# A change to a kernel

A Trainium2 kernel in Tile. Each change is traced through the code before it is run; then its result is given, and at the end why.

## The inputs

From the reference program:

~~~python
D_MODEL = 1024
BATCH = 1
SEQ = 1024
DEPTH = 1
N_HEADS = 16
HEAD_DIM = 64
ATTN_WIDTH = N_HEADS * HEAD_DIM
KV_LATENT = 128
IDX_HEADS = 8
IDX_DIM = 64
TOPK_MAX = 256
Q_BLOCK = 128
RNN_WIDTH = 1024
RNN_BLOCKS = 16
RNN_BLOCK_DIM = RNN_WIDTH // RNN_BLOCKS
CONV_WIDTH = 4
LRU_C = 8.0
NORM_EPS = 1e-6
SPLITS = (ATTN_WIDTH, KV_LATENT, IDX_HEADS * IDX_DIM, IDX_DIM, IDX_HEADS, ATTN_WIDTH, RNN_WIDTH, RNN_WIDTH, 2 * D_MODEL)
IN_WIDTH = sum(SPLITS)
kernel_name = 'hybrid_dsa_rglru_gated_block'
_drawn_inputs = setup_inputs
def setup_inputs(seed: int = 0) -> dict:
    key = jax.random.key(seed)
    ks = jax.random.split(key, 24)
    f32 = jnp.float32
    def nrm(k, shape, scale):
        return jax.random.normal(k, shape, f32) * scale
    u = jax.random.uniform(ks[20], (DEPTH, RNN_WIDTH), f32, minval=0.9, maxval=0.999)
    return {
        'x': jax.random.normal(ks[0], (BATCH, SEQ, D_MODEL), f32),
        'norm_gain': 1.0 + nrm(ks[1], (DEPTH, D_MODEL), 0.01),
        'w_in': nrm(ks[2], (DEPTH, D_MODEL, IN_WIDTH), D_MODEL ** -0.5),
        'b_merge': nrm(ks[3], (DEPTH, 2 * D_MODEL), 0.01),
        'kv_norm_gain': 1.0 + nrm(ks[4], (DEPTH, KV_LATENT), 0.01),
        'w_uk': nrm(ks[5], (DEPTH, N_HEADS, KV_LATENT, HEAD_DIM), KV_LATENT ** -0.5),
        'w_uv': nrm(ks[6], (DEPTH, N_HEADS, KV_LATENT, HEAD_DIM), KV_LATENT ** -0.5),
        'idx_ln_gain': 1.0 + nrm(ks[7], (DEPTH, IDX_DIM), 0.01),
        'idx_ln_bias': nrm(ks[8], (DEPTH, IDX_DIM), 0.01),
        'w_attn_proj': nrm(ks[9], (DEPTH, ATTN_WIDTH, D_MODEL), ATTN_WIDTH ** -0.5),
        'conv_w': nrm(ks[10], (DEPTH, CONV_WIDTH, RNN_WIDTH), CONV_WIDTH ** -0.5),
        'conv_b': nrm(ks[11], (DEPTH, RNN_WIDTH), 0.01),
        'w_rg_a': nrm(ks[12], (DEPTH, RNN_BLOCKS, RNN_BLOCK_DIM, RNN_BLOCK_DIM), RNN_BLOCK_DIM ** -0.5),
        'b_rg_a': nrm(ks[13], (DEPTH, RNN_WIDTH), 0.01),
        'w_rg_x': nrm(ks[14], (DEPTH, RNN_BLOCKS, RNN_BLOCK_DIM, RNN_BLOCK_DIM), RNN_BLOCK_DIM ** -0.5),
        'b_rg_x': nrm(ks[15], (DEPTH, RNN_WIDTH), 0.01),
        'lru_lambda': jnp.log(u) - jnp.log1p(-u),
        'w_rnn_proj': nrm(ks[16], (DEPTH, RNN_WIDTH, D_MODEL), RNN_WIDTH ** -0.5),
        'w_out': nrm(ks[17], (DEPTH, D_MODEL, D_MODEL), D_MODEL ** -0.5),
        'final_norm_gain': 1.0 + nrm(ks[18], (D_MODEL,), 0.01),
    }
def setup_inputs(seed=0):
    import zlib
    import numpy as np
    out = dict(_drawn_inputs(seed))
    spreads = {}
    factors = {'norm_gain': 3.038,
     'b_merge': 25.393,
     'kv_norm_gain': 8.0,
     'idx_ln_gain': 4.535,
     'idx_ln_bias': 6.169,
     'conv_b': 8.0,
     'b_rg_a': 64.0,
     'b_rg_x': 64.0,
     'final_norm_gain': 33.701}
    for name, (base, spread) in spreads.items():
        noise = np.random.default_rng([zlib.crc32(name.encode()), seed]).standard_normal(out[name].shape)
        drawn = base * np.exp(spread * noise) if base else spread * noise
        out[name] = __import__('jax').numpy.asarray(drawn.astype(out[name].dtype))
    for name, factor in factors.items():
        out[name] = (out[name] * factor).astype(out[name].dtype)
    return out
~~~

## The kernel

This version passes the check below. Parts that the changes do not touch are left out, as marked.

~~~python
from contextlib import ExitStack
import concourse.bass as bass
import concourse.tile as tile
from concourse import mybir
from concourse._compat import with_exitstack
from concourse.masks import make_identity
F32 = mybir.dt.float32
F32R = mybir.dt.float32r
BF16 = mybir.dt.bfloat16
I32 = mybir.dt.int32
AF = mybir.ActivationFunctionType
ALU = mybir.AluOpType
AX = mybir.AxisListType
PSUM = bass.MemoryType.PSUM
P = 128
S = 1024
D = 1024
KT = D // P
NB = S // P
HEADS = 16
HD = 64
IH = 8
TOPK = 256
B0 = TOPK // P
EPS = 1e-6
BIG = 2.0 ** 100
NEG = -3.0e38
SLOPES = [2.0 ** (-(h + 1) / 2.0) for h in range(HEADS)]
G_QIDX, G_MA, G_XR, G_GR, G_MR, G_Q, G_GA = 0, 4, 12, 20, 28, 36, 44
V_BM, V_CW, V_CB, V_BA, V_BX, V_LAM, V_KVG, V_LNG, V_LNB, V_N = 0, 16, 48, 56, 64, 72, 80, 81, 82, 83
def off(b):
    return P * b * (b + 1) // 2
def chunks(n, w=512):
    return [(c, min(w, n - c)) for c in range(0, n, w)]
@with_exitstack
def hybrid_kernel(ctx: ExitStack, tc: tile.TileContext, x, w_b, w_a, w_ap, w_rp, w_o, vecs,
                  gain_in, gain_out, w_uk, w_uv, w_rg, out):
    nc = tc.nc
    pool = lambda name, bufs=1, **k: ctx.enter_context(tc.tile_pool(name=name, bufs=bufs, **k))
    base = pool("base")
    wp = pool("wp", 2)
    ps = pool("ps", 2, space=PSUM)
    def zt(name):
        return ps.tile([P, 512], F32, tag="z", name=name, bufs=3)
    def lt(name):
        return ps.tile([P, 512], F32, tag="l", name=name, bufs=2)
    def tt(name):
        return ps.tile([P, 512], F32, tag="t", name=name, bufs=2)
    def ot(name):
        return ps.tile([P, 512], F32, tag="o", name=name, bufs=1)
    ident = base.tile([P, P], F32, name="ident")
    make_identity(nc, ident)
    vec = base.tile([P, V_N], F32, name="vec")
    nc.sync.dma_start(vec, vecs)
    u_r = [tc.dram_tile([P, S], F32, name=f"u_r{c}") for c in range(8)]
    u_a = [tc.dram_tile([P, S], F32, name=f"u_a{c}") for c in range(8)]
    ga_d = [tc.dram_tile([P, S], F32, name=f"ga_d{c}") for c in range(8)]
    mr_d = [tc.dram_tile([P, S], F32, name=f"mr_d{c}") for c in range(8)]
    def split(hi, lo, raw, eng=None):
        nc.scalar.activation(hi, raw, AF.Copy)
        (eng or nc.gpsimd).tensor_tensor(out=lo, in0=raw, in1=hi.bitcast(F32), op=ALU.subtract)
    def load_w(src, name):
        raw = wp.tile([P, 1024], F32, tag="wraw", name=f"wraw_{name}")
        nc.sync.dma_start(raw, src)
        hi = wp.tile([P, 1024], F32R, tag="whi", name=f"whi_{name}")
        lo = wp.tile([P, 1024], F32R, tag="wlo", name=f"wlo_{name}")
        split(hi, lo, raw)
        return hi, lo
    def three(acc, pairs):
        n = len(pairs)
        for k, (ah, al, bh, bl) in enumerate(pairs):
            nc.tensor.matmul(acc, ah, bh, start=(k == 0), stop=False)
            nc.tensor.matmul(acc, ah, bl, start=False, stop=False)
            nc.tensor.matmul(acc, al, bh, start=False, stop=(k == n - 1))
    def proj(w, rhs, name, cols=((0, 512), (512, 512))):
        hi, lo = w
        rh, rl = rhs
        for c0, n in cols:
            acc = zt(f"z_{name}_{c0}")
            three(acc[:, :n], [(hi[:, k * P:(k + 1) * P], lo[:, k * P:(k + 1) * P],
                                rh[:, k, c0:c0 + n], rl[:, k, c0:c0 + n]) for k in range(KT)])
            yield c0, n, acc[:, :n]
    def rsqrt_mean(pl, ss, n, cnt, tag):
        v = pl.tile([P, n], F32, name=f"v_{tag}", tag=f"v_{tag[:2]}")
        y = pl.tile([P, n], F32, name=f"y_{tag}", tag=f"y_{tag[:2]}")
        t = pl.tile([P, n], F32, name=f"t_{tag}", tag=f"t_{tag[:2]}")
        nc.vector.tensor_scalar(v, ss, 1.0 / cnt, EPS, op0=ALU.mult, op1=ALU.add)
        nc.scalar.activation(t, v, AF.Sqrt)
        nc.vector.reciprocal(y, t)
        nc.vector.tensor_tensor(out=t, in0=y, in1=y, op=ALU.mult)
        nc.vector.tensor_tensor(out=t, in0=t, in1=v, op=ALU.mult)
        nc.vector.tensor_scalar(t, t, -0.5, 1.5, op0=ALU.mult, op1=ALU.add)
        nc.vector.tensor_tensor(out=y, in0=y, in1=t, op=ALU.mult)
        return y
    sp8 = base.tile([P, 8], F32, name="sp8")
    nsp8 = base.tile([P, 8], F32, name="nsp8")
    with tc.tile_pool(name="spp", bufs=1) as spp:
        lam = vec[:, V_LAM:V_LAM + 8]
        nl = spp.tile([P, 8], F32, name="nl")
        ab = spp.tile([P, 8], F32, name="ab")
        e = spp.tile([P, 8], F32, name="e")
        z = spp.tile([P, 8], F32, name="z")
        z2 = spp.tile([P, 8], F32, name="z2")
        h = spp.tile([P, 8], F32, name="h")
        nc.vector.tensor_scalar(nl, lam, -1.0, None, op0=ALU.mult)
        nc.vector.tensor_tensor(out=ab, in0=nl, in1=lam, op=ALU.max)
        nc.scalar.activation(e, ab, AF.Exp, scale=-1.0)
# ... lines 108 to 120 left out
    with ExitStack() as p12:
        xnp = p12.enter_context(tc.tile_pool(name="xnp", bufs=1))
        xh = xnp.tile([P, KT, S], F32R, tag="xh", name="xh")
        xl = xnp.tile([P, KT, S], F32R, tag="xl", name="xl")
        cnh = xnp.tile([P, S], F32R, name="cnh")
        cnl = xnp.tile([P, S], F32R, name="cnl")
        sc = xnp.tile([P, off(NB)], F32, tag="sc", name="sc")
        with tc.tile_pool(name="xprep", bufs=3) as xp:
            gin = xp.tile([P, D], F32, name="gin", bufs=1)
            nc.sync.dma_start(gin, gain_in.partition_broadcast(P))
            for i in range(NB):
                xt = xp.tile([P, D], F32, tag="xt", name=f"xt{i}")
                nc.sync.dma_start(xt, x[i * P:(i + 1) * P, :])
                xn = xp.tile([P, D], F32, tag="xn", name=f"xn{i}", bufs=2)
                ss = xp.tile([P, 1], F32, tag="ss", name=f"ss{i}")
# ... lines 136 to 148 left out
        xhl = (xh, xl)
        with ExitStack() as p1:
            ip = p1.enter_context(tc.tile_pool(name="ip", bufs=1))
            kih = ip.tile([P, S], F32R, name="kih")
            kil = ip.tile([P, S], F32R, name="kil")
            wi = ip.tile([P, NB, IH], F32, name="wi")
            T0 = B0 * P
            qi = [ip.tile([P, S - T0], F32R, name=f"qi{j}") for j in range(IH)]
            with tc.tile_pool(name="ap_", bufs=1) as ap:
                araw = ap.tile([P, KT * 200], F32, name="araw")
                nc.sync.dma_start(araw, w_a)
                ah = ap.tile([P, KT, 200], F32R, name="ah")
                al = ap.tile([P, KT, 200], F32R, name="al")
                split(ah.rearrange("p k n -> p (k n)"), al.rearrange("p k n -> p (k n)"), araw)
                za = ap.tile([P, NB, 200], F32, name="za")
# ... lines 164 to 170 left out
                mu = ap.tile([P, NB], F32, name="mu")
                nc.vector.tensor_reduce(mu, kz, axis=AX.X, op=ALU.add)
                nc.vector.tensor_scalar(mu, mu, 1.0 / HD, None, op0=ALU.mult)
                kc = ap.tile([P, NB, HD], F32, name="kc")
                nc.vector.tensor_tensor(out=kc, in0=kz, in1=mu[:, :, None].to_broadcast([P, NB, HD]),
                                        op=ALU.subtract)
                sq = ap.tile([P, NB, P], F32, name="sq")
                nc.scalar.activation(sq[:, :, :HD], kc, AF.Square)
                kss = ap.tile([P, NB], F32, name="kss")
                nc.vector.tensor_reduce(kss, sq[:, :, :HD], axis=AX.X, op=ALU.add)
                kr = rsqrt_mean(ap, kss, NB, HD, "k")
                kd = ap.tile([P, NB, 2, HD], F32, name="kd")
# ... lines 183 to 185 left out
                kf = ap.tile([P, 512], F32, name="kf")
# ... lines 187 to 199 left out
                css = ap.tile([P, NB], F32, name="css")
                nc.vector.tensor_reduce(css, sq, axis=AX.X, op=ALU.add)
                cr = rsqrt_mean(ap, css, NB, P, "c")
                cn = ap.tile([P, NB, P], F32, name="cn")
# ... lines 204 to 214 left out
            rp = p1.enter_context(tc.tile_pool(name="rp", bufs=4))
            for g in range(IH // 2):
# ... lines 217 to 227 left out
                for j in (2 * g, 2 * g + 1):
                    for b in range(B0, NB):
                        L = P * (b + 1)
                        s = sc[:, off(b):off(b) + L]
                        t0 = (b - B0) * P
                        r = rp.tile([P, S], F32, tag="r", name=f"r{b}_{j}")
# ... lines 234 to 244 left out
            for b in range(NB):
                L = P * (b + 1)
# ... lines 247 to 253 left out
        def recurrence(rn, fill):
            rgr = [rn.tile([P, 2, P], F32, name=f"rgr{e}", bufs=1) for e in range(2)]
            for e in range(2):
                nc.gpsimd.memset(rgr[e], 0.0)
            for g in range(4):
                st = []
                for c in (2 * g, 2 * g + 1):
                    T = lambda nm, dt=F32, w=S: rn.tile([P, w], dt, tag=nm, name=f"{nm}{c}")
# ... lines 262 to 266 left out
                    rgh = rn.tile([P, 2, P], F32R, tag="rgh", name=f"rgh{c}")
                    rgl = rn.tile([P, 2, P], F32R, tag="rgl", name=f"rgl{c}")
# ... lines 269 to 279 left out
                    xch = rn.tile([P, S], F32R, tag="xch", name=f"xch{c}", bufs=1)
                    xcl = rn.tile([P, S], F32R, tag="xcl", name=f"xcl{c}", bufs=1)
# ... lines 282 to 300 left out
                for c, r, ig, sg in st:
                    a = rn.tile([P, S], F32, tag="a", name=f"a{c}")
                    sq = rn.tile([P, S], F32, tag="sq", name=f"sq{c}")
# ... lines 304 to 314 left out
        def topk(kp, kp2):
            nb = NB - B0
            SL = lambda b: sc[:, off(b):off(b) + P * (b + 1)]
            junk = kp.tile([P, S], BF16, name="junk")
            cnt = kp.tile([P, nb], F32, name="cnt")
            thr = kp.tile([P, nb], I32, name="thr")
            fail = kp.tile([P, nb], I32, name="fail")
            def count(thr_of, op):
                for b in range(B0, NB):
                    nc.vector.tensor_scalar(junk[:, :P * (b + 1)], SL(b), thr_of(b - B0), None, op0=op,
                                            op1=ALU.add, accum_out=cnt[:, b - B0:b - B0 + 1])
            count(lambda i: 0.0, ALU.is_ge)
            nc.vector.tensor_scalar(fail, cnt, TOPK - 0.5, -1.0, op0=ALU.is_lt, op1=ALU.mult)
            nc.vector.tensor_scalar(thr, fail, 1 << 30, None, op0=ALU.bitwise_xor)
            thf = thr.bitcast(F32)
            for k in range(30, -1, -1):
                count(lambda i: thf[:, i:i + 1], ALU.is_ge)
                nc.vector.tensor_scalar(fail, cnt, TOPK - 0.5, float(2 ** k), op0=ALU.is_lt, op1=ALU.mult)
                if k:
                    nc.vector.scalar_tensor_tensor(thr, fail, 1 << (k - 1), thr, op0=ALU.bitwise_xor,
                                                   op1=ALU.bitwise_xor)
                else:
                    nc.vector.tensor_tensor(out=thr, in0=thr, in1=fail, op=ALU.bitwise_xor)
            count(lambda i: thf[:, i:i + 1], ALU.is_gt)
            need = kp.tile([P, nb], F32, name="need")
            nc.vector.tensor_scalar(need, cnt, -BIG, TOPK * BIG, op0=ALU.mult, op1=ALU.add)
            ones = kp.tile([P, 1], F32, name="ones")
            nc.gpsimd.memset(ones, 1.0)
            for b in range(B0, NB):
                L = P * (b + 1)
                i = b - B0
                s = SL(b)
                th = thf[:, i:i + 1]
                eq = kp2.tile([P, S], F32, tag="eq", name=f"eq{b}")[:, :L]
                pre = kp2.tile([P, S], F32, tag="pre", name=f"pre{b}")[:, :L]
                dist = kp2.tile([P, S], F32, tag="dist", name=f"dist{b}")[:, :L]
                nc.gpsimd.iota(dist, pattern=[[-1, L]], base=b * P, channel_multiplier=1,
                               allow_small_or_imprecise_dtypes=True)
                nc.vector.tensor_scalar(eq, s, th, BIG, op0=ALU.is_equal, op1=ALU.mult)
                nc.vector.tensor_tensor_scan(pre, ones.to_broadcast([P, L]), eq, 0.0, op0=ALU.mult, op1=ALU.add)
                nc.vector.scalar_tensor_tensor(eq, pre, need[:, i:i + 1], eq, op0=ALU.is_gt, op1=ALU.mult)
                nc.vector.tensor_scalar(s, s, th, BIG, op0=ALU.is_lt, op1=ALU.mult)
                nc.vector.tensor_tensor(out=s, in0=s, in1=eq, op=ALU.add)
                nc.gpsimd.tensor_tensor(out=s, in0=s, in1=dist, op=ALU.add)
        with ExitStack() as p3a:
            kp = p3a.enter_context(tc.tile_pool(name="kp", bufs=1))
            grp = p3a.enter_context(tc.tile_pool(name="grp", bufs=3))
            gr = {}
            def merge_r(n):
                g = gr[n] = grp.tile([P, S], F32, tag="gr", name=f"grm{n}")
                w = load_w(w_b[G_MR + n], f"mr{n}")
                for c0, m, acc in proj(w, xhl, f"mr{n}"):
                    nc.scalar.activation(g[:, c0:c0 + m], acc, AF.Sigmoid,
                                         bias=vec[:, V_BM + 8 + n:V_BM + 9 + n])
            def merge_a(n):
                g = grp.tile([P, S], F32, tag="gr", name=f"ga{n}")
                w = load_w(w_b[G_MA + n], f"ma{n}")
                for c0, m, acc in proj(w, xhl, f"ma{n}"):
                    nc.scalar.activation(g[:, c0:c0 + m], acc, AF.Sigmoid, bias=vec[:, V_BM + n:V_BM + n + 1])
                nc.sync.dma_start(ga_d[n], g)
            with tc.tile_pool(name="rn", bufs=2) as rn:
# ... lines 376 to 378 left out
            urp = p3a.enter_context(tc.tile_pool(name="urp", bufs=1))
            kp2 = p3a.enter_context(tc.tile_pool(name="kp2", bufs=1))
            urh = urp.tile([P, KT, S], F32R, name="urh")
            url = urp.tile([P, KT, S], F32R, name="url")
            for c in range(8):
                raw = wp.tile([P, S], F32, tag="wraw", name=f"ur{c}")
                nc.sync.dma_start(raw, u_r[c])
                split(urh[:, c], url[:, c], raw, nc.vector)
# ... lines 387 to 395 left out
        with tc.tile_pool(name="at", bufs=2) as at:
            vts, qts, kss, uks, os_, sgs = {}, {}, {}, {}, {}, {}
            def values(hp):
                ur = at.tile([P, 2, 2, HD], F32, tag="ur", bufs=1, name=f"uraw{hp}")
                nc.sync.dma_start(ur[:, 0], w_uk[:, 2 * hp:2 * hp + 2])
                nc.sync.dma_start(ur[:, 1], w_uv[:, 2 * hp:2 * hp + 2])
                ukh = at.tile([P, 2, 2, HD], F32R, tag="ukh", bufs=1, name=f"ukh{hp}")
                ukl = at.tile([P, 2, 2, HD], F32R, tag="ukl", bufs=1, name=f"ukl{hp}")
                for e in range(2):
                    split(ukh[:, :, e], ukl[:, :, e], ur[:, 0])
                uks[hp] = (ukh, ukl)
                uvh = at.tile([P, P], F32R, tag="uvh", bufs=1, name=f"uvh{hp}")
                uvl = at.tile([P, P], F32R, tag="uvl", bufs=1, name=f"uvl{hp}")
                split(uvh, uvl, ur[:, 1].rearrange("p h d -> p (h d)"))
                vt = [at.tile([P, NB, P], F32R, tag="vt", name=f"vt{hp}_{e}", bufs=4) for e in range(2)]
                for g in range(2):
                    acc = zt(f"v{hp}_{g}")
                    for i in range(4):
                        s0 = (4 * g + i) * P
                        three(acc[:, i * P:(i + 1) * P], [(cnh[:, s0:s0 + P], cnl[:, s0:s0 + P], uvh, uvl)])
                    av = acc.rearrange("p (i n) -> p i n", i=4)
                    for e in range(2):
                        a, b = e * HD, (1 - e) * HD
                        hi = vt[e][:, 4 * g:4 * g + 4, a:a + HD]
                        nc.scalar.activation(hi, av[:, :, e * HD:(e + 1) * HD], AF.Copy)
                        nc.vector.tensor_tensor(out=vt[e][:, 4 * g:4 * g + 4, b:b + HD],
                                                in0=av[:, :, e * HD:(e + 1) * HD], in1=hi.bitcast(F32),
                                                op=ALU.subtract)
                    for e in range(2):
                        vts[2 * hp + e] = vt[e]
            def queries(hp):
                w = load_w(w_b[G_Q + hp], f"q{hp}")
                qt = [at.tile([P, S], F32R, tag="qt", name=f"qt{hp}_{e}", bufs=3) for e in range(2)]
                for c0, n, acc in proj(w, xhl, f"q{hp}"):
                    for e in range(2):
                        a, b = e * HD, (1 - e) * HD
                        qs = -(HD ** -0.5) / SLOPES[2 * hp + e]
                        hi = qt[e][a:a + HD, c0:c0 + n]
                        nc.scalar.activation(hi, acc[a:a + HD], AF.Copy, scale=qs)
                        nc.vector.scalar_tensor_tensor(qt[e][b:b + HD, c0:c0 + n], acc[a:a + HD], qs,
                                                       hi.bitcast(F32), op0=ALU.mult, op1=ALU.subtract)
                for e in range(2):
                    qts[2 * hp + e] = qt[e]
            def keys(h):
                ukh, ukl = uks[h // 2]
                e = h % 2
                kh = at.tile([P, S], F32R, tag="kh", name=f"kh{h}")
                kl = at.tile([P, S], F32R, tag="kl", name=f"kl{h}")
                for c0, n in chunks(S):
                    acc = zt(f"k{h}_{c0}")
                    three(acc, [(ukh[:, e].rearrange("p u d -> p (u d)"),
                                 ukl[:, e].rearrange("p u d -> p (u d)"),
                                 cnh[:, c0:c0 + n], cnl[:, c0:c0 + n])])
                    nc.scalar.activation(kh[:, c0:c0 + n], acc, AF.Copy)
                    nc.vector.tensor_tensor(out=kl[:, c0:c0 + n], in0=acc,
                                            in1=kh[:, c0:c0 + n].bitcast(F32), op=ALU.subtract)
                kss[h] = (kh, kl)
            def gate(hp):
                w = load_w(w_b[G_GA + hp], f"g{hp}")
                sg = sgs[hp] = at.tile([P, S], F32, tag="sg", name=f"sga{hp}", bufs=1)
                for c0, n, acc in proj(w, xhl, f"g{hp}"):
                    nc.scalar.activation(sg[:, c0:c0 + n], acc, AF.Tanh, scale=0.5)
                    nc.vector.scalar_tensor_tensor(sg[:, c0:c0 + n], sg[:, c0:c0 + n], 1.0, acc,
                                                   op0=ALU.add, op1=ALU.mult)
            def gated(hp):
                o, sg = os_[hp], sgs[hp]
                nc.vector.scalar_tensor_tensor(o, o, 0.5, sg, op0=ALU.mult, op1=ALU.mult)
                if hp + 1 < HEADS // 2:
                    nc.sync.dma_start(u_a[hp], o)
            def attend(h):
                hp, e = divmod(h, 2)
                kh, kl = kss[h]
                vt, qt = vts[h], qts[h]
                if e == 0:
                    os_[hp] = at.tile([P, S], F32, tag="o", name=f"o{hp}", bufs=1)
                o = os_[hp]
                for tg in range(NB // 2):
                    pr = []
                    for b in (2 * tg, 2 * tg + 1):
                        L = P * (b + 1)
                        l = at.tile([P, S], F32, tag="l", name=f"l{h}_{b}", bufs=4)
                        m = at.tile([P, 4], F32, tag="m", name=f"m{h}_{b}", bufs=4)
                        mi = None
                        for ci, (c0, n) in enumerate(chunks(L)):
                            acc = lt(f"l{h}_{b}_{c0}")
                            q = qt[:, b * P:(b + 1) * P]
                            nc.tensor.matmul(acc[:, :n], q, kh[:, c0:c0 + n], start=True, stop=False)
                            nc.tensor.matmul(acc[:, :n], q, kl[:, c0:c0 + n], start=False, stop=True)
                            nc.vector.tensor_tensor_reduce(
                                out=l[:, c0:c0 + n], in0=sc[:, off(b) + c0:off(b) + c0 + n],
                                in1=acc[:, :n], scale=SLOPES[h], scalar=3e38 if mi is None else mi,
                                op0=ALU.add, op1=ALU.min, accum_out=m[:, ci:ci + 1])
                            mi = m[:, ci:ci + 1]
                        nc.scalar.activation(l[:, :L], l[:, :L], AF.Exp, scale=-1.0, bias=mi,
                                             accum_out=m[:, 2:3])
                        nc.vector.reciprocal(m[:, 3:4], m[:, 2:3])
                        nc.vector.tensor_scalar(l[:, :L], l[:, :L], m[:, 3:4], None, op0=ALU.mult)
                        pr.append(l)
                    oacc = ot(f"o{h}_{tg}")
                    for jj in range(tg + 1):
                        last = jj == tg
                        tp = tt(f"pT{h}_{tg}_{jj}")
                        blk = [(2 * jj, 0), (2 * jj, 1), (2 * jj + 1, 1)] if last else \
                            [(2 * jj, 0), (2 * jj, 1), (2 * jj + 1, 0), (2 * jj + 1, 1)]
                        for k, (j, u) in enumerate(blk):
                            nc.tensor.transpose(tp[:, k * P:(k + 1) * P], pr[u][:, j * P:(j + 1) * P], ident)
                        n = len(blk) * P
                        ph = at.tile([P, 512], F32R, tag="ph", name=f"ph{h}_{tg}_{jj}", bufs=4)
                        pl = at.tile([P, 512], F32R, tag="pl", name=f"pl{h}_{tg}_{jj}", bufs=4)
                        nc.scalar.activation(ph[:, :n], tp[:, :n], AF.Copy)
                        nc.vector.tensor_tensor(out=pl[:, :n], in0=tp[:, :n], in1=ph[:, :n].bitcast(F32),
                                                op=ALU.subtract)
                        for q_, t_ in ((0, ph), (1, pl)):
                            st = jj == 0 and q_ == 0
                            nc.tensor.matmul(oacc[:, 0:256], vt[:, 2 * jj, :], t_[:, 0:256],
                                             start=st, stop=False)
                            if last:
                                nc.tensor.matmul(oacc[:, 128:256], vt[:, 2 * jj + 1, :],
                                                 t_[:, 256:384], start=False, stop=(q_ == 1))
                            else:
                                nc.tensor.matmul(oacc[:, 0:256], vt[:, 2 * jj + 1, :],
                                                 t_[:, 256:512], start=False, stop=False)
                    a, b = e * HD, (1 - e) * HD
                    tmp = at.tile([P, 256], F32, tag="otmp", name=f"ot{h}_{tg}")
                    nc.scalar.activation(tmp[a:a + HD], oacc[b:b + HD, 0:256], AF.Copy)
                    nc.vector.tensor_tensor(out=o[a:a + HD, tg * 256:(tg + 1) * 256],
                                            in0=oacc[a:a + HD, 0:256], in1=tmp[a:a + HD], op=ALU.add)
            NP2 = HEADS // 2
            ua = {}
            def recall(cs):
                if not ua:
                    ua[0] = xnp.tile([P, KT, S], F32R, tag="xh", name="uah")
                    ua[1] = xnp.tile([P, KT, S], F32R, tag="xl", name="ual")
                for c in cs:
                    if c == NP2 - 1:
                        raw = os_[c]
                    else:
                        raw = wp.tile([P, S], F32, tag="wraw", name=f"ua{c}")
                        nc.sync.dma_start(raw, u_a[c])
                    split(ua[0][:, c], ua[1][:, c], raw, nc.vector if c == NP2 - 1 else nc.gpsimd)
            values(0)
            queries(0)
            keys(0)
            for hp in range(NP2):
                last = hp + 1 == NP2
                if last:
                    gate(hp)
                attend(2 * hp)
                keys(2 * hp + 1)
                if last:
                    recall(range(NP2 - 1))
                attend(2 * hp + 1)
                if not last:
                    gate(hp)
                gated(hp)
                if not last:
                    values(hp + 1)
                    queries(hp + 1)
                    keys(2 * hp + 2)
            recall([NP2 - 1])
        fp = p12.enter_context(tc.tile_pool(name="fp", bufs=1))
        mh = fp.tile([P, KT, S], F32R, name="mh")
        ml = fp.tile([P, KT, S], F32R, name="ml")
        wo = [None, None]
        woh0 = xnp.tile([P, off(NB)], F32R, tag="sc", name="woh0")
        wo[0] = (woh0[:, :KT * 512].rearrange("p (k n) -> p k n", k=KT), fp.tile([P, KT, 512], F32R, name="wol0"))
        def load_wo(hf):
            hi, lo = wo[hf]
            for c in range(0, KT, 2):
                raw = wp.tile([P, 1024], F32, tag="wraw", name=f"wo{hf}_{c}")
                nc.sync.dma_start(raw, w_o[hf, :, c:c + 2].rearrange("p k n -> p (k n)"))
                split(hi[:, c:c + 2].rearrange("p k n -> p (k n)"),
                      lo[:, c:c + 2].rearrange("p k n -> p (k n)"), raw, nc.vector)
        for n in range(8):
            w = load_w(w_ap[n], f"ap{n}")
            g = fp.tile([P, S], F32, tag="gg", name=f"gg{n}")
            r = fp.tile([P, S], F32, tag="mr", name=f"mrl{n}")
            nc.sync.dma_start(g, ga_d[n])
            nc.sync.dma_start(r, mr_d[n])
            for c0, m, acc in proj(w, (ua[0], ua[1]), f"ap{n}"):
                nc.vector.tensor_tensor(out=g[:, c0:c0 + m], in0=g[:, c0:c0 + m], in1=acc, op=ALU.mult)
# ... lines 577 to 579 left out
        wo1 = xnp.tile([P, 2, KT, 512], F32R, tag="xh", name="wo1")
        wo[1] = (wo1[:, 0], wo1[:, 1])
        load_wo(1)
        y = xnp.tile([P, NB, D], F32, tag="xl", name="y")
        gout = fp.tile([P, D], F32, tag="mr", name="gout")
        nc.sync.dma_start(gout, gain_out.partition_broadcast(P))
        for hf in range(2):
            for i in range(NB):
                xt = fp.tile([P, 512], F32, tag="xt2", name=f"x2_{hf}_{i}", bufs=2)
# ... lines 589 to 593 left out
                if hf:
                    sq = fp.tile([P, D], F32, tag="gg", name=f"fsq{i}")
                    ss = fp.tile([P, 1], F32, tag="ss2", name=f"fss{i}", bufs=2)
# ... lines 597 to 599 left out
                    nc.sync.dma_start(out[i * P:(i + 1) * P, :], y[:, i])
def layout(i):
    import numpy as np
    f = {k: np.asarray(v) for k, v in i.items()}
# ... lines 604 to 606 left out
    q, ckv, qidx, kidx, widx, gat, xr, gr, mg = [part(n) for n in range(9)]
    def groups(m, n=P):
        return m.reshape(KT, P, m.shape[1] // n, n).transpose(2, 1, 0, 3)
    def tile_groups(m):
        g = groups(m)
        return g.reshape(g.shape[0], P, KT * P)
    a = {}
    a['x'] = f['x'][0]
    a['w_b'] = np.concatenate([tile_groups(m) for m in (qidx, mg[:, :1024], xr, gr, mg[:, 1024:], q, gat)])
# ... lines 616 to 618 left out
    a['w_o'] = groups(f['w_out'][0], 512)
# ... lines 620 to 632 left out
TC_KW = dict(schedule_with_timeline_sim=True)
OUT_SHAPE = (1024, 1024)
def kernel(**inputs):
# ... lines 636 to 640 left out
    for name, a in layout(inputs).items():
        arrays[f"in_{name}_dram"] = a
        args.append(nc.dram_tensor(f"in_{name}_dram", a.shape, mybir.dt.from_np(a.dtype), kind="ExternalInput").ap())
    o = nc.dram_tensor("out_0_dram", OUT_SHAPE, mybir.dt.from_np(_np.dtype('float32')), kind="ExternalOutput").ap()
# ... lines 645 to 649 left out
~~~

## The check

Each version is built for the chip and then run in the instruction-level simulator with its race detector on. The run must end, and the outputs must be finite and agree with the reference within bounds. A version can fail by a data race, a semaphore race, a deadlock, NaN or inf, wrong values, a read of memory that it has not written, or a refusal by the build. The simulator fills memory that was never written with NaN and refuses most reads of bytes that still belong to an earlier tile. Tile gives a tile its slot at its first write; tiles of one tag take their slots in the order in which the code first writes them, while other ready work may be reordered; a deadlock over slots is found when the kernel is built.

## Change 1, to the kernel above

~~~diff
--- before.py
+++ after.py
@@ -59,27 +59,39 @@
     def split(hi, lo, raw, eng=None):
         nc.scalar.activation(hi, raw, AF.Copy)
         (eng or nc.gpsimd).tensor_tensor(out=lo, in0=raw, in1=hi.bitcast(F32), op=ALU.subtract)
-    def load_w(src, name):
-        raw = wp.tile([P, 1024], F32, tag="wraw", name=f"wraw_{name}")
+    def load_half(src, name):
+        raw = wp.tile([P, 512], F32, tag="wraw", name=f"wraw_{name}")
         nc.sync.dma_start(raw, src)
-        hi = wp.tile([P, 1024], F32R, tag="whi", name=f"whi_{name}")
-        lo = wp.tile([P, 1024], F32R, tag="wlo", name=f"wlo_{name}")
+        hi = wp.tile([P, 512], F32R, tag="whi", name=f"whi_{name}", bufs=4)
+        lo = wp.tile([P, 512], F32R, tag="wlo", name=f"wlo_{name}", bufs=4)
         split(hi, lo, raw)
         return hi, lo
+    def load_w(src, name):
+        return [load_half(src[:, c:c + 512], f"{name}_{c}") for c in (0, 512)]
     def three(acc, pairs):
         n = len(pairs)
         for k, (ah, al, bh, bl) in enumerate(pairs):
             nc.tensor.matmul(acc, ah, bh, start=(k == 0), stop=False)
             nc.tensor.matmul(acc, ah, bl, start=False, stop=False)
             nc.tensor.matmul(acc, al, bh, start=False, stop=(k == n - 1))
-    def proj(w, rhs, name, cols=((0, 512), (512, 512))):
-        hi, lo = w
+    def proj_steps(w, rhs, name, evac, cols=((0, 512), (512, 512)), ks=range(KT)):
         rh, rl = rhs
         for c0, n in cols:
-            acc = zt(f"z_{name}_{c0}")
-            three(acc[:, :n], [(hi[:, k * P:(k + 1) * P], lo[:, k * P:(k + 1) * P],
-                                rh[:, k, c0:c0 + n], rl[:, k, c0:c0 + n]) for k in range(KT)])
-            yield c0, n, acc[:, :n]
+            acc = zt(f"z_{name}_{c0}")[:, :n]
+            for k in ks:
+                wh, wl = (t[:, k % 4 * P:(k % 4 + 1) * P] for t in w[k // 4])
+                xh_, xl_ = rh[:, k, c0:c0 + n], rl[:, k, c0:c0 + n]
+                nc.tensor.matmul(acc, wh, xh_, start=(k == 0), stop=False)
+                nc.tensor.matmul(acc, wh, xl_, start=False, stop=False)
+                nc.tensor.matmul(acc, wl, xh_, start=False, stop=(k == KT - 1))
+                yield 3
+            evac(c0, n, acc)
+    def proj(w, rhs, name, cols=((0, 512), (512, 512))):
+        for c0, n in cols:
+            done = []
+            for _ in proj_steps(w, rhs, name, lambda *a: done.append(a), ((c0, n),)):
+                pass
+            yield done[0]
     def rsqrt_mean(pl, ss, n, cnt, tag):
         v = pl.tile([P, n], F32, name=f"v_{tag}", tag=f"v_{tag[:2]}")
         y = pl.tile([P, n], F32, name=f"y_{tag}", tag=f"y_{tag[:2]}")
@@ -381,9 +393,10 @@
             urh = urp.tile([P, KT, S], F32R, name="urh")
             url = urp.tile([P, KT, S], F32R, name="url")
             for c in range(8):
-                raw = wp.tile([P, S], F32, tag="wraw", name=f"ur{c}")
-                nc.sync.dma_start(raw, u_r[c])
-                split(urh[:, c], url[:, c], raw, nc.vector)
+                for c0 in (0, 512):
+                    raw = wp.tile([P, 512], F32, tag="wraw", name=f"ur{c}_{c0}")
+                    nc.sync.dma_start(raw, u_r[c][:, c0:c0 + 512])
+                    split(urh[:, c, c0:c0 + 512], url[:, c, c0:c0 + 512], raw, nc.vector)
             for n in range(8):
                 g = gr[n]
                 w = load_w(w_rp[n], f"rp{n}")
@@ -393,9 +406,13 @@
                 if n + 3 < 8:
                     merge_r(n + 3)
             topk(kp, kp2)
-        with tc.tile_pool(name="at", bufs=2) as at:
-            vts, qts, kss, uks, os_, sgs = {}, {}, {}, {}, {}, {}
-            def values(hp):
+        NP2 = HEADS // 2
+        uah = {}
+        with ExitStack() as p2:
+            at = p2.enter_context(tc.tile_pool(name="at", bufs=2))
+            p2.enter_context(tc.manual_schedule(engines={mybir.EngineType.PE}))
+            vts, qts, kss, uks, os_, sgs, ws = {}, {}, {}, {}, {}, {}, {}
+            def load_kv(hp):
                 ur = at.tile([P, 2, 2, HD], F32, tag="ur", bufs=1, name=f"uraw{hp}")
                 nc.sync.dma_start(ur[:, 0], w_uk[:, 2 * hp:2 * hp + 2])
                 nc.sync.dma_start(ur[:, 1], w_uv[:, 2 * hp:2 * hp + 2])
@@ -403,16 +420,19 @@
                 ukl = at.tile([P, 2, 2, HD], F32R, tag="ukl", bufs=1, name=f"ukl{hp}")
                 for e in range(2):
                     split(ukh[:, :, e], ukl[:, :, e], ur[:, 0])
-                uks[hp] = (ukh, ukl)
                 uvh = at.tile([P, P], F32R, tag="uvh", bufs=1, name=f"uvh{hp}")
                 uvl = at.tile([P, P], F32R, tag="uvl", bufs=1, name=f"uvl{hp}")
                 split(uvh, uvl, ur[:, 1].rearrange("p h d -> p (h d)"))
+                uks[hp] = (ukh, ukl, uvh, uvl)
+            def values(hp):
+                uvh, uvl = uks[hp][2:]
                 vt = [at.tile([P, NB, P], F32R, tag="vt", name=f"vt{hp}_{e}", bufs=4) for e in range(2)]
                 for g in range(2):
                     acc = zt(f"v{hp}_{g}")
                     for i in range(4):
                         s0 = (4 * g + i) * P
                         three(acc[:, i * P:(i + 1) * P], [(cnh[:, s0:s0 + P], cnl[:, s0:s0 + P], uvh, uvl)])
+                        yield 1.5
                     av = acc.rearrange("p (i n) -> p i n", i=4)
                     for e in range(2):
                         a, b = e * HD, (1 - e) * HD
@@ -421,12 +441,11 @@
                         nc.vector.tensor_tensor(out=vt[e][:, 4 * g:4 * g + 4, b:b + HD],
                                                 in0=av[:, :, e * HD:(e + 1) * HD], in1=hi.bitcast(F32),
                                                 op=ALU.subtract)
-                    for e in range(2):
-                        vts[2 * hp + e] = vt[e]
+                for e in range(2):
+                    vts[2 * hp + e] = vt[e]
             def queries(hp):
-                w = load_w(w_b[G_Q + hp], f"q{hp}")
                 qt = [at.tile([P, S], F32R, tag="qt", name=f"qt{hp}_{e}", bufs=3) for e in range(2)]
-                for c0, n, acc in proj(w, xhl, f"q{hp}"):
+                def evac(c0, n, acc):
                     for e in range(2):
                         a, b = e * HD, (1 - e) * HD
                         qs = -(HD ** -0.5) / SLOPES[2 * hp + e]
@@ -434,10 +453,11 @@
                         nc.scalar.activation(hi, acc[a:a + HD], AF.Copy, scale=qs)
                         nc.vector.scalar_tensor_tensor(qt[e][b:b + HD, c0:c0 + n], acc[a:a + HD], qs,
                                                        hi.bitcast(F32), op0=ALU.mult, op1=ALU.subtract)
+                yield from proj_steps(ws.pop(("q", hp)), xhl, f"q{hp}", evac)
                 for e in range(2):
                     qts[2 * hp + e] = qt[e]
             def keys(h):
-                ukh, ukl = uks[h // 2]
+                ukh, ukl = uks[h // 2][:2]
                 e = h % 2
                 kh = at.tile([P, S], F32R, tag="kh", name=f"kh{h}")
                 kl = at.tile([P, S], F32R, tag="kl", name=f"kl{h}")
@@ -449,34 +469,49 @@
                     nc.scalar.activation(kh[:, c0:c0 + n], acc, AF.Copy)
                     nc.vector.tensor_tensor(out=kl[:, c0:c0 + n], in0=acc,
                                             in1=kh[:, c0:c0 + n].bitcast(F32), op=ALU.subtract)
+                    yield 3
                 kss[h] = (kh, kl)
             def gate(hp):
-                w = load_w(w_b[G_GA + hp], f"g{hp}")
                 sg = sgs[hp] = at.tile([P, S], F32, tag="sg", name=f"sga{hp}", bufs=1)
-                for c0, n, acc in proj(w, xhl, f"g{hp}"):
+                def evac(c0, n, acc):
                     nc.scalar.activation(sg[:, c0:c0 + n], acc, AF.Tanh, scale=0.5)
                     nc.vector.scalar_tensor_tensor(sg[:, c0:c0 + n], sg[:, c0:c0 + n], 1.0, acc,
                                                    op0=ALU.add, op1=ALU.mult)
+                yield from proj_steps(ws.pop(("g", hp)), xhl, f"g{hp}", evac)
+            def recall(cs):
+                if not uah:
+                    uah[0] = xnp.tile([P, KT, S], F32R, tag="xh", name="uah")
+                    uah[1] = xnp.tile([P, KT, S], F32R, tag="xl", name="ual")
+                for c in cs:
+                    for c0 in (0, 512):
+                        if c == NP2 - 1:
+                            raw = os_[c][:, c0:c0 + 512]
+                        else:
+                            raw = wp.tile([P, 512], F32, tag="wraw", name=f"ua{c}_{c0}")
+                            nc.sync.dma_start(raw, u_a[c][:, c0:c0 + 512])
+                        split(uah[0][:, c, c0:c0 + 512], uah[1][:, c, c0:c0 + 512], raw,
+                              nc.vector if c == NP2 - 1 else nc.gpsimd)
             def gated(hp):
                 o, sg = os_[hp], sgs[hp]
                 nc.vector.scalar_tensor_tensor(o, o, 0.5, sg, op0=ALU.mult, op1=ALU.mult)
-                if hp + 1 < HEADS // 2:
+                if hp + 1 < NP2:
                     nc.sync.dma_start(u_a[hp], o)
-            def attend(h):
-                hp, e = divmod(h, 2)
-                kh, kl = kss[h]
-                vt, qt = vts[h], qts[h]
-                if e == 0:
-                    os_[hp] = at.tile([P, S], F32, tag="o", name=f"o{hp}", bufs=1)
-                o = os_[hp]
-                for tg in range(NB // 2):
-                    pr = []
-                    for b in (2 * tg, 2 * tg + 1):
+            prs = {}
+            def logits():
+                for h in range(HEADS):
+                    for b in range(NB):
                         L = P * (b + 1)
-                        l = at.tile([P, S], F32, tag="l", name=f"l{h}_{b}", bufs=4)
-                        m = at.tile([P, 4], F32, tag="m", name=f"m{h}_{b}", bufs=4)
+                        while h not in kss or h not in qts:
+                            yield None
+                        (kh, kl), qt = kss[h], qts[h]
+                        if b < 4:
+                            l = at.tile([P, 512], F32, tag="ls", name=f"l{h}_{b}", bufs=4)
+                        else:
+                            l = at.tile([P, S], F32, tag="lb", name=f"l{h}_{b}", bufs=4)
+                        m = at.tile([P, 4], F32, tag="m", name=f"m{h}_{b}", bufs=8)
                         mi = None
-                        for ci, (c0, n) in enumerate(chunks(L)):
+                        ch = chunks(L)
+                        for ci, (c0, n) in enumerate(ch):
                             acc = lt(f"l{h}_{b}_{c0}")
                             q = qt[:, b * P:(b + 1) * P]
                             nc.tensor.matmul(acc[:, :n], q, kh[:, c0:c0 + n], start=True, stop=False)
@@ -486,72 +521,141 @@
                                 in1=acc[:, :n], scale=SLOPES[h], scalar=3e38 if mi is None else mi,
                                 op0=ALU.add, op1=ALU.min, accum_out=m[:, ci:ci + 1])
                             mi = m[:, ci:ci + 1]
-                        nc.scalar.activation(l[:, :L], l[:, :L], AF.Exp, scale=-1.0, bias=mi,
-                                             accum_out=m[:, 2:3])
-                        nc.vector.reciprocal(m[:, 3:4], m[:, 2:3])
-                        nc.vector.tensor_scalar(l[:, :L], l[:, :L], m[:, 3:4], None, op0=ALU.mult)
-                        pr.append(l)
-                    oacc = ot(f"o{h}_{tg}")
+                            if ci == len(ch) - 1:
+                                nc.scalar.activation(l[:, :L], l[:, :L], AF.Exp, scale=-1.0, bias=mi,
+                                                     accum_out=m[:, 2:3])
+                                nc.vector.reciprocal(m[:, 3:4], m[:, 2:3])
+                                nc.vector.tensor_scalar(l[:, :L], l[:, :L], m[:, 3:4], None, op0=ALU.mult)
+                                prs[h, b] = l
+                                if b == NB - 1:
+                                    seen["l"] = h + 1
+                            yield 2 * max(n, 256) / 512
+            lg = logits()
+            ahead = [0]
+            def advance(n):
+                while ahead[0] < n:
+                    w = next(lg, 0)
+                    if w is None:
+                        if not fill():
+                            raise RuntimeError("no keys or queries to go on with")
+                        continue
+                    ahead[0] += 1
+                    if w == 0:
+                        return
+                    work(w)
+            items = []
+            seen = {"l": 0, "o": 0}
+            state = {"i": 0, "gen": None, "w": 0, "debt": 0.0}
+            weights = []
+            makers = {"v": values, "q": queries, "k": keys, "g": gate}
+            def prefetch(n):
+                while state["w"] < len(weights) and state["w"] < n:
+                    kind, hp = weights[state["w"]]
+                    ws[kind, hp] = load_w(w_b[(G_Q if kind == "q" else G_GA) + hp], f"{kind}{hp}")
+                    state["w"] += 1
+            def fill():
+                while True:
+                    if state["gen"] is None:
+                        if state["i"] == len(items):
+                            return 0
+                        kind, n = items[state["i"]]
+                        if (kind == "k" and n - 2 >= seen["l"] or kind == "q" and 2 * n - 2 >= seen["l"]
+                                or kind == "v" and n - 2 >= seen["o"] or kind == "g" and n - 1 >= seen["o"]):
+                            return 0
+                        state["i"] += 1
+                        if kind in "qg":
+                            prefetch(weights.index((kind, n)) + 2)
+                        if kind == "q":
+                            load_kv(n)
+                        if kind == "u":
+                            recall(range(NP2 - 1))
+                            continue
+                        state["gen"] = makers[kind](n)
+                    w = next(state["gen"], None)
+                    if w is not None:
+                        return w
+                    state["gen"] = None
+            def work(w):
+                state["debt"] += w * RATIO
+                while state["debt"] > 0:
+                    f = fill()
+                    if not f:
+                        state["debt"] = 0.0
+                        return
+                    state["debt"] -= f
+            RATIO = 1.2
+            items += [("q", 0), ("k", 0), ("v", 0)]
+            for hp in range(NP2):
+                items.append(("k", 2 * hp + 1))
+                if hp + 1 < NP2:
+                    items += [("q", hp + 1), ("k", 2 * hp + 2), ("v", hp + 1), ("g", hp)]
+                else:
+                    items += [("g", hp), ("u", 0)]
+            weights += [i for i in items if i[0] in "qg"]
+            LEAD = 7
+            advance(LEAD)
+            chunk = 0.0
+            late = []
+            def outputs(h, tg, jj, vt, ph, pl, oacc):
+                last = jj == tg
+                for q_, t_ in ((0, ph), (1, pl)):
+                    nc.tensor.matmul(oacc[:, 0:256], vt[:, 2 * jj, :], t_[:, 0:256],
+                                     start=(jj == 0 and q_ == 0), stop=False)
+                    if last:
+                        nc.tensor.matmul(oacc[:, 128:256], vt[:, 2 * jj + 1, :],
+                                         t_[:, 256:384], start=False, stop=(q_ == 1))
+                    else:
+                        nc.tensor.matmul(oacc[:, 0:256], vt[:, 2 * jj + 1, :],
+                                         t_[:, 256:512], start=False, stop=False)
+                if last:
+                    hp, e = divmod(h, 2)
+                    if e == 0 and tg == 0:
+                        os_[hp] = at.tile([P, S], F32, tag="o", name=f"o{hp}", bufs=1)
+                    o = os_[hp]
+                    a, b = e * HD, (1 - e) * HD
+                    tmp = at.tile([P, 256], F32, tag="otmp", name=f"ot{h}_{tg}")
+                    nc.scalar.activation(tmp[a:a + HD], oacc[b:b + HD, 0:256], AF.Copy)
+                    nc.vector.tensor_tensor(out=o[a:a + HD, tg * 256:(tg + 1) * 256],
+                                            in0=oacc[a:a + HD, 0:256], in1=tmp[a:a + HD], op=ALU.add)
+                    if e == 1 and tg == NB // 2 - 1:
+                        while hp not in sgs or state["gen"] is not None and items[state["i"] - 1] == ("g", hp):
+                            fill()
+                        gated(hp)
+                        seen["o"] = hp + 1
+                work(2.0)
+            for h in range(HEADS):
+                for tg in range(NB // 2):
+                    oacc = None
                     for jj in range(tg + 1):
                         last = jj == tg
+                        chunk += 1.2
+                        advance(LEAD + int(chunk))
+                        while (h, 2 * tg + 1) not in prs or h not in vts:
+                            if (h, 2 * tg + 1) not in prs:
+                                advance(ahead[0] + 1)
+                            else:
+                                fill()
+                        pr = [prs[h, 2 * tg], prs[h, 2 * tg + 1]]
                         tp = tt(f"pT{h}_{tg}_{jj}")
                         blk = [(2 * jj, 0), (2 * jj, 1), (2 * jj + 1, 1)] if last else \
                             [(2 * jj, 0), (2 * jj, 1), (2 * jj + 1, 0), (2 * jj + 1, 1)]
                         for k, (j, u) in enumerate(blk):
                             nc.tensor.transpose(tp[:, k * P:(k + 1) * P], pr[u][:, j * P:(j + 1) * P], ident)
                         n = len(blk) * P
-                        ph = at.tile([P, 512], F32R, tag="ph", name=f"ph{h}_{tg}_{jj}", bufs=4)
-                        pl = at.tile([P, 512], F32R, tag="pl", name=f"pl{h}_{tg}_{jj}", bufs=4)
+                        ph = at.tile([P, 512], F32R, tag="ph", name=f"ph{h}_{tg}_{jj}", bufs=3)
+                        pl = at.tile([P, 512], F32R, tag="pl", name=f"pl{h}_{tg}_{jj}", bufs=3)
                         nc.scalar.activation(ph[:, :n], tp[:, :n], AF.Copy)
                         nc.vector.tensor_tensor(out=pl[:, :n], in0=tp[:, :n], in1=ph[:, :n].bitcast(F32),
                                                 op=ALU.subtract)
-                        for q_, t_ in ((0, ph), (1, pl)):
-                            st = jj == 0 and q_ == 0
-                            nc.tensor.matmul(oacc[:, 0:256], vt[:, 2 * jj, :], t_[:, 0:256],
-                                             start=st, stop=False)
-                            if last:
-                                nc.tensor.matmul(oacc[:, 128:256], vt[:, 2 * jj + 1, :],
-                                                 t_[:, 256:384], start=False, stop=(q_ == 1))
-                            else:
-                                nc.tensor.matmul(oacc[:, 0:256], vt[:, 2 * jj + 1, :],
-                                                 t_[:, 256:512], start=False, stop=False)
-                    a, b = e * HD, (1 - e) * HD
-                    tmp = at.tile([P, 256], F32, tag="otmp", name=f"ot{h}_{tg}")
-                    nc.scalar.activation(tmp[a:a + HD], oacc[b:b + HD, 0:256], AF.Copy)
-                    nc.vector.tensor_tensor(out=o[a:a + HD, tg * 256:(tg + 1) * 256],
-                                            in0=oacc[a:a + HD, 0:256], in1=tmp[a:a + HD], op=ALU.add)
-            NP2 = HEADS // 2
-            ua = {}
-            def recall(cs):
-                if not ua:
-                    ua[0] = xnp.tile([P, KT, S], F32R, tag="xh", name="uah")
-                    ua[1] = xnp.tile([P, KT, S], F32R, tag="xl", name="ual")
-                for c in cs:
-                    if c == NP2 - 1:
-                        raw = os_[c]
-                    else:
-                        raw = wp.tile([P, S], F32, tag="wraw", name=f"ua{c}")
-                        nc.sync.dma_start(raw, u_a[c])
-                    split(ua[0][:, c], ua[1][:, c], raw, nc.vector if c == NP2 - 1 else nc.gpsimd)
-            values(0)
-            queries(0)
-            keys(0)
-            for hp in range(NP2):
-                last = hp + 1 == NP2
-                if last:
-                    gate(hp)
-                attend(2 * hp)
-                keys(2 * hp + 1)
-                if last:
-                    recall(range(NP2 - 1))
-                attend(2 * hp + 1)
-                if not last:
-                    gate(hp)
-                gated(hp)
-                if not last:
-                    values(hp + 1)
-                    queries(hp + 1)
-                    keys(2 * hp + 2)
+                        work(2.0)
+                        if late:
+                            outputs(*late.pop())
+                        if oacc is None:
+                            oacc = ot(f"o{h}_{tg}")
+                        late.append((h, tg, jj, vts[h], ph, pl, oacc))
+            outputs(*late.pop())
+            while fill():
+                pass
             recall([NP2 - 1])
         fp = p12.enter_context(tc.tile_pool(name="fp", bufs=1))
         mh = fp.tile([P, KT, S], F32R, name="mh")
@@ -561,18 +665,17 @@
         wo[0] = (woh0[:, :KT * 512].rearrange("p (k n) -> p k n", k=KT), fp.tile([P, KT, 512], F32R, name="wol0"))
         def load_wo(hf):
             hi, lo = wo[hf]
-            for c in range(0, KT, 2):
-                raw = wp.tile([P, 1024], F32, tag="wraw", name=f"wo{hf}_{c}")
-                nc.sync.dma_start(raw, w_o[hf, :, c:c + 2].rearrange("p k n -> p (k n)"))
-                split(hi[:, c:c + 2].rearrange("p k n -> p (k n)"),
-                      lo[:, c:c + 2].rearrange("p k n -> p (k n)"), raw, nc.vector)
+            for k in range(KT):
+                raw = wp.tile([P, 512], F32, tag="wraw", name=f"wo{hf}_{k}")
+                nc.sync.dma_start(raw, w_o[hf, :, k])
+                split(hi[:, k], lo[:, k], raw, nc.vector)
         for n in range(8):
             w = load_w(w_ap[n], f"ap{n}")
             g = fp.tile([P, S], F32, tag="gg", name=f"gg{n}")
             r = fp.tile([P, S], F32, tag="mr", name=f"mrl{n}")
             nc.sync.dma_start(g, ga_d[n])
             nc.sync.dma_start(r, mr_d[n])
-            for c0, m, acc in proj(w, (ua[0], ua[1]), f"ap{n}"):
+            for c0, m, acc in proj(w, (uah[0], uah[1]), f"ap{n}"):
                 nc.vector.tensor_tensor(out=g[:, c0:c0 + m], in0=g[:, c0:c0 + m], in1=acc, op=ALU.mult)
             nc.vector.tensor_tensor(out=g, in0=g, in1=r, op=ALU.add)
             split(mh[:, n], ml[:, n], g)
~~~

### Trace

1. The diff, hunk by hunk.
 - `load_half`/`load_w`: `wraw` becomes 512 columns wide (2 slots); `whi` and `wlo` become 512 wide with 4 slots. A weight is now two pairs.
 - `proj_steps`/`proj`: the same matmuls in tag `z`, with a yield after each k.
 - `urh`/`url` loading, `recall` and `load_wo` work in pieces of 512 columns.
 - Attention: `manual_schedule` on PE. `values`, `queries`, `keys` and `gate` become generators under `fill`. `logits` runs ahead through `advance`. Tag `l` in SBUF splits into `ls` and `lb`; `m` has 8 slots, `ph`/`pl` have 3. `outputs` lags one step.
 - `ua` becomes `uah`.

2. Projection values. For k=0..3, `w[k // 4]` is half 0 with columns 0, 128, 256, 384; for k=4..7 it is half 1 with the same local columns. These equal the old `k * P` columns. `start` is at k=0 and `stop` at k=7, on the third product. Does `proj` yield before `evac`? The for loop exhausts the inner generator, so `done[0]` holds `(c0, n, acc)`. `load_wo` takes `w_o[hf, :, k]`, [128,512], into `hi[:, k]`, which is the same mapping as before.

3. Weight slots. `weights` is q0, q1, g0, q2, g1, and so on. Starting item i calls `prefetch(i + 2)`, so i and i+1 are loaded: 2 weights × 2 halves = 4 slots. At q1 the load of g0 takes q0's slots, and q0's matmuls are already traced because only one generator is open. At g0, q2 takes q1's slots. `ws.pop` always finds its key.

4. Small weights. `load_kv(n)` reuses the single `ukh` and `uvh` slots at the start of q n. The items before q1 are v0 and k1, the last readers of hp 0; k3 and v1 precede q2. They close in list order.

5. Can a PE instruction wait for a later PE instruction?
 - `qt` has 3 slots: qt(2n+1) takes the slot of qt(2n-2). The gate `2 * n - 2 >= seen["l"]` blocks until that head's logits are traced.
 - `kh`/`kl` have 2 slots: `n - 2 >= seen["l"]` does the same.
 - `vt` has 4: v n takes hp n-2's tiles, and `n - 2 >= seen["o"]` waits for the outputs.
 - `sg` has 1: `n - 1 >= seen["o"]`, set after `gated`.

6. Do logits overrun the `ls`/`lb` slots? Per head there are 4 + 4·2 = 12 chunks and 1+2+3+4 = 10 transpose steps, and 10 × 1.2 = 12, so the lead stays at 7. At global step t the traced count is 7 + int(1.2t).
 - ls(h+1,0), chunk 12h+13: needs t ≥ 10h+5; ls(h,0) is last transposed at 10h+1.
 - ls(h+1,3), chunk 12h+16: t ≥ 10h+8; old last use 10h+3.
 - lb(h+1,4), chunk 12h+17: t ≥ 10h+9; old last use 10h+6.
 - lb(h+1,5), chunk 12h+19: about 10h+10; old last use 10h+6.
 - lb(h+1,6), chunk 12h+21: t ≥ 10h+12; old last use 10h+10.
 - lb(h+1,7), chunk 12h+23: t ≥ 10h+14; old last use 10h+10.
 Every reuse follows the old reader in PE order. A rounding error in `chunk` moves a step by one at most, later rather than earlier.

7. Are the rows ready? Step 10h+1 needs chunk 2, step 2 chunk 4 (9 traced), step 4 chunk 8 (11 traced), step 7 chunk 12 (15 traced). The forced `advance` is not needed, so it cannot break step 6.

8. Do the Python loops end?
 - First trip: q0, k0, v0 and k1 pass their gates with `seen["l"]` = 0. q1 stops (0 >= 0) until head 0's logits are traced. Head 1 needs only k1.
 - Middle: logits of head 5 need k5, behind v2 and g1, which need `seen["o"]` ≥ 1. With lead 7 the transposes are already past head 4, so hp 0 is finished.
 - `h not in vts` at h=2hp: v(hp) needs hp-2 < `seen["o"]`, and that is hp-1 then, since the single late entry belongs to hp-1.
 - The wait for `sgs[hp]`: v(hp+1) and g(hp) need `seen["o"]` ≥ hp, true; q(hp+1) and k(2hp+2) need head 2hp's logits, true. If the closing `fill` meets a blocked item it returns 0 with `gen` None, which ends the loop.
 - After logits are exhausted, `next(lg, 0)` gives 0 and returns.

9. The lagged outputs. At step t the order is transposes t, `ph`/`pl` t, then outputs t-1. Two of the three `ph` slots are live. A new `ot` is written only after the previous group's `last` outputs and evacuation are traced. Tag `t` is read by ScalarE and VectorE only, into slots freed by earlier PE work. Banks: 3+2+2+1 = 8.

10. Interleaved accumulation. The Trainium skill's PSUM page says `first_mm` clears written-bits over its bank and quadrants. Open groups of `z`, `l` and `o` are in separate banks. Inside `values`, each 128-column group completes before the next start in that bank, and the data remains. In `oacc`, `start` occurs only at jj=0 with `ph`; columns 0:256 are written first, and 128:256 accumulates after. Operands have the same memories and engines as before: GpSimd splits touch SBUF only.

11. Tail. `("u", 0)` follows g7, the last reader of `xh`/`xl`. g7 requires `seen["o"]` ≥ 7, so `gated(6)` has written `u_a[6]`. Chunk 7 comes from `os_[7]` after the final `outputs`. `uah` is then complete for the projection.

12. Space, attention phase, per partition. `wp`: 4096 + 8192 + 8192 = 20480 (before: 24576). `xnp`: 65536 + 8192 + 18432 = 92160. `at`: small weights 4096, `vt` 16384, `qt` 12288, `kh`/`kl` 16384, `sg` and `o` 8192, `ls` 8192, `lb` 16384, `ph`/`pl` 12288, `otmp` 2048, giving 96256; `m` 8 × 32 = 256. Sum 209152, plus printed base tiles of about 930, gives about 210080 against about 212800. The old sum was 128 bytes smaller, so unseen base tiles that fitted have nearly the same room.

13. The deciding definition left over is `tc.manual_schedule`, about which the Trainium skill does not say; the printed use fixes PE order, and under that order no cycle was found. Omitted callers of `load_w` in kernel and recurrence are not visible.

14. Forecast: a pass. The riskiest access is the write of lb(h+1,6) over lb(h,6), closed by `advance(LEAD + int(chunk))`, which reaches it two steps after the last transpose. The remaining risk is the scheduling call and a slot deadlock at its boundary.

Verdict before the run: it passes the check (chance of passing: 85 in 100).

### Result

The version passed the check.

## Why change 1 passed

A near version deadlocked:

~~~text
DeadlockException: Deadlock detected!
Tile uraw5_7560 (needed by I-7561, InstDMACopy from kernel.py::417) is waiting for a slot of tag 'ur' of pool 'at' (bufs=1); all of that tag's slots are held by uraw4_6951.
Tile ukh4_6954 (needed by I-6956, InstActivation from kernel.py::60) is waiting for a slot of tag 'ukh' of pool 'at' (bufs=1); all of that tag's slots are held by ukh3_6347.
Tile uvh4_6960 (needed by I-6962, InstActivation from kernel.py::60) is waiting for a slot of tag 'uvh' of pool 'at' (bufs=1); all of that tag's slots are held by uvh3_6353.
[cut]
~~~

From that version to this one:

~~~diff
--- before.py
+++ after.py
@@ -528,4 +528,6 @@
                                 nc.vector.tensor_scalar(l[:, :L], l[:, :L], m[:, 3:4], None, op0=ALU.mult)
                                 prs[h, b] = l
+                                if b == NB - 1:
+                                    seen["l"] = h + 1
                             yield 2 * max(n, 256) / 512
             lg = logits()
@@ -543,4 +545,5 @@
                     work(w)
             items = []
+            seen = {"l": 0, "o": 0}
             state = {"i": 0, "gen": None, "w": 0, "debt": 0.0}
             weights = []
@@ -557,4 +560,7 @@
                             return 0
                         kind, n = items[state["i"]]
+                        if (kind == "k" and n - 2 >= seen["l"] or kind == "q" and 2 * n - 2 >= seen["l"]
+                                or kind == "v" and n - 2 >= seen["o"] or kind == "g" and n - 1 >= seen["o"]):
+                            return 0
                         state["i"] += 1
                         if kind in "qg":
@@ -616,4 +622,5 @@
                             fill()
                         gated(hp)
+                        seen["o"] = hp + 1
                 work(2.0)
             for h in range(HEADS):
~~~

The easiest place to break is `fill()`. PE order is fixed by `manual_schedule`, so a filler matmul traced too early can need a slot whose last reader comes later on PE.

By weights, one head pair earns 2 × (19 + 40) × 1.2 = 141.6 of filler debt, while its q, k, v and g items supply only 48 + 12 + 12 + 48 = 120. Filler therefore drifts ahead unless stopped. The line beginning `if (kind == "k" and n - 2 >= seen["l"]` stops it. `kh` has 2 slots, so head n waits for head n-2's logits. The last `qt` of pair n takes head 2n-2's slot. `vt` waits for pair n-2's outputs, and `sg` for pair n-1's `gated`.

The near version lacked this gate and both `seen` updates, and the build found a deadlock. Its message shows `uraw5` waiting on `uraw4`, `ukh4` on `ukh3` and `uvh4` on `uvh3`. `uraw4` is read by the splits into `ukh4` and `uvh4`, and `ukh3` and `uvh3` are read by matmuls on PE, so the printed waits lead back to PE readers that had not released their tiles. The message is cut; the closing PE pair is likely a `qt`, `kh`, `vt` or `sg` write ahead of its slot's last reader. The deciding rule, slots freed only after their readers under a fixed PE order, rests on the code and the message.

On a chip. No chip run of this version is shown, and a pass in the simulator leaves that open.

The trace in hindsight. The forecast was right. Step 5 decided it by matching each gate to its slot count; step 8 showed that the gates let the loops end. False in step 8: "the transposes are already past head 4". Head 5's first logit is chunk 61, reached when 7 + int(1.2t) ≥ 61, so t = 45, the fifth of head 4's ten steps. Pair 0 is finished by then, so the conclusion stands. The recounts in steps 6, 7 and 12 hold. Step 13 rested on an unprinted `manual_schedule` and left-out `load_w` callers. The pass settles the doubts about the scheduling call, its slot boundary and the space.

To carry over. When filler work is interleaved into a fixed PE order by a work ratio, check for each rotating tag that a gate holds the filler until the last reader of the reused slot is already traced, and that the gates still let every wait loop end.
